# Transformer layer with windowed and memory attention, convolution and routed experts

A Trainium2 kernel in raw Bass, and a series of changes to it. Each change is traced through the code, then its result is given.

Each engine runs its own program, and semaphores alone order them. The first part computes normalisation, projections, windowed and memory attention and a gated convolution; routing then lists tokens for 32 experts, with up to 20 overflow blocks, in blocks of `CAP = 104` rows. For each block the twelve weight tiles pass through a pipeline: Sync loads a chunk of two tiles, the Scalar engine copies a tile into one of four `high_b` buffers, the Vector and GpSimd engines write the remainder into `low_b`, and the Tensor engine multiplies and raises `w_used`. `LEAD = 3` sets how many tiles the split runs ahead of the products. GpSimd gathers token rows into `xg` and adds finished rows into `y_tbl`.

## The inputs

The reference program's inputs, by name, type and shape:

~~~text
x_prompt: float32 [1, 512, 1024]
x_sample: float32 [8, 4, 1024]
mem_prompt: float32 [1, 256, 1024]
cache_win_k: float32 [1, 8, 128, 2, 64]
cache_win_v: float32 [1, 8, 128, 2, 64]
state_conv: float32 [1, 8, 2, 256]
cache_mem_k: float32 [1, 8, 256, 4, 64]
cache_mem_v: float32 [1, 8, 256, 4, 64]
g_attn_norm: float32 [1, 1024]
w_in: float32 [1, 1024, 1792]
conv_w: float32 [1, 3, 256]
attn_sinks: float32 [1, 8]
g_mem_norm: float32 [1, 1024]
w_mem_kv: float32 [1, 1024, 512]
g_mix_out: float32 [1, 1024]
w_out: float32 [1, 1024, 1024]
g_ffn_norm: float32 [1, 1024]
w_router: float32 [1, 1024, 32]
b_router: float32 [1, 32]
w_gate_up: float32 [1, 32, 1024, 2048]
b_gate_up: float32 [1, 32, 2048]
w_down: float32 [1, 32, 1024, 1024]
b_down: float32 [1, 32, 1024]
g_final: float32 [1024]
~~~

## The kernel

This version passes the check below. Parts that the changes do not touch are left out, as marked.

~~~python
from contextlib import ExitStack
import numpy as np
import concourse.bass as bass
from concourse import mybir
F32 = mybir.dt.float32
F32R = mybir.dt.float32r
I32 = mybir.dt.int32
U32 = mybir.dt.uint32
ALU = mybir.AluOpType
ACT = mybir.ActivationFunctionType
AX = mybir.AxisListType
P = 128
D = 1024
KD = D // P
NPR, NB, TS = 512, 8, 4
NSM = NB * TS
NT = NPR + NSM
NTT = 5
HD = 64
WIN = 128
NMEM = 256
NE, TOPK = 32, 4
LIMIT, ALPHA = 7.0, 1.702
EPS = 1e-5
SCALE = HD ** -0.5
ROWS = [P, P, P, P, NSM]
HALF = NT // 2
BIG = -1e30
CAP = 104
EXTRA = 20
UB = 4
NCH = 6
CHW = 4096
HALVES = 2 * NCH
HW = CHW // 2
LEAD = 3
HBUF = 4
POOL_T = (2, 5, 8, 11)
NBUF = NCH + HBUF // 2
assert NE % UB == 0 and EXTRA % UB == 0 and HALVES % HBUF == 0
BLOCKS = -(-NT // CAP)
assert EXTRA >= (NT * TOPK) // CAP
_C = {}
# ... lines 44 to 49 left out
NCONST = _n
# ... lines 51 to 53 left out
    def put(name, v):
        c[:, slice(*_C[name])] = v
# ... lines 56 to 81 left out
def build(nc, x_prompt, x_sample, mem_prompt, cache_win_k, cache_win_v, win_kT, mem_kT, cache_mem_v,
# ... lines 83 to 86 left out
    with ctx:
        const_dram = nc.inline_tensor(constants(), name="shape_constants")
        const_dram = const_dram.ap() if hasattr(const_dram, "ap") else const_dram
        hn_tbl = nc.dram_tensor("hn_tbl", (NT, D), F32, kind="Internal").ap()
        y_tbl = nc.dram_tensor("y_tbl", (NT + CAP, D), F32, kind="Internal").ap()
        def sb(name, w, dt=F32):
            return ctx.enter_context(nc.sbuf_tensor(name, [P, w], dt))
        sems = {}
        def sem(name):
            if name not in sems:
                sems[name] = ctx.enter_context(nc.semaphore(name))
            return sems[name]
        with nc.sbuf_tensor("ring", [P, NBUF * CHW], F32) as ring:
            pass
        with ExitStack() as over:
            raw_b = [over.enter_context(nc.sbuf_tensor(f"raw{q}", [P, CHW], F32)) for q in range(NCH)]
        low_b = [sb(f"low{q}", CHW, F32R) for q in range(NCH)]
        high_b = [sb(f"high{i}", HW, F32R) for i in range(HBUF)]
        with nc.sbuf_tensor("area", [P, 8192 + 13 * NT], F32) as area:
# ... lines 106 to 119 left out
        def c_(name, rows=P):
            a, b = _C[name]
            return cst[0:rows, a:b]
        ident = c_("ident")
        def view(t, off, shape):
            n = int(np.prod(shape))
            names = " ".join(f"d{i}" for i in range(len(shape)))
            ap = t[:, off:off + n]
            if len(shape) == 1:
                return ap
            return ap.rearrange(f"p ({names}) -> p {names}", **{f"d{i}": s for i, s in enumerate(shape)})
        xrow = view(area, 0, [NTT, D])
        memrow = view(area, NTT * D, [2, D])
        junk = view(area, 7 * D, [D])
        wo = view(area, 0, [KD, D])
        zT = view(area, 8192, [13, NT])
        memT = view(area, 8192, [KD, NMEM])
        END = NBUF * CHW
        wi_off = END - KD * 1792
        wi = view(ring, wi_off, [KD, 1792])
        xT0 = view(ring, wi_off - KD * NT, [KD, NT])
        wm = view(ring, wi_off - KD * NT - KD * 512, [KD, 512])
        S_OFF = wi_off - KD * NT - 6144
# ... lines 143 to 151 left out
        ST = view(ring, o + 14464, [256])
# ... lines 153 to 165 left out
        def moe_buf(shape):
            v = view(area, a[0], shape)
            a[0] += int(np.prod(shape))
            return v
        xg = moe_buf([2, D])
        xH, xL, aH, aL = (view(area_r, a[0] + i * KD * CAP, [KD, CAP]) for i in range(4))
        a[0] += 4 * KD * CAP
        gt = moe_buf([2, 512])
        sg = moe_buf([2, 512])
        up = moe_buf([2, 512])
        yrow = moe_buf([2, D])
        hot = moe_buf([2, NTT, CAP])
        NVC = NE + EXTRA + 1
        a_route = a[0]
        posm = moe_buf([NTT, NVC])
        gate = moe_buf([NTT, NVC])
        rv = moe_buf([2, NTT, 3])
        gcol = moe_buf([UB])
        cnt = moe_buf([NE])
        ptab = moe_buf([NVC])
        wk2 = moe_buf([2])
        nbig = max(NTT * TOPK, EXTRA) * NE
        big1, big2, big3 = (view(area, i * nbig, [nbig]) for i in range(3))
        wk = view(area, 4096, [12, 160])
        assert a[0] <= 8192 + 13 * NT, a[0]
        assert 3 * nbig <= 4096
        yf = view(ring, 2 * CHW, [NTT, D])
        jf = view(ring, 2 * CHW + NTT * D, [D])
        gfin = view(ring, 2 * CHW + (NTT + 1) * D, [D])
        kvr = view(ring, CHW, [NTT, 256])
        mkT = view(ring, CHW + 1280, [2, 256])
        mkv = view(ring, CHW + 1792, [2, 512])
        sbias = view(ring, CHW + 2816, [2, 160])
        assert CHW + 2816 + 320 <= S_OFF
        bias_raw = view(ring, 0, [3 * D])
        wr = wr_t[:, :].rearrange("p (k e) -> p k e", k=KD)
        us = us_t[:, :].rearrange("p (c b r) -> p c b r", c=2, b=NB)
        lg = lg_t[:, :].rearrange("p (j e) -> p j e", j=NTT)
        ss7, ms7, rs7 = small[:, 0:7], small[:, 8:15], small[:, 16:23]
# ... lines 205 to 213 left out
        G_ATTN, G_MEM, G_MIX, CONVW, STATE = 0, 8, 16, 24, 30
        psum = ctx.enter_context(nc.psum_tensor("psum", [P, 8 * 512], F32))
        banks = [psum[:, i * 512:(i + 1) * 512] for i in range(8)]
        def wait(eng, name, value):
            if not isinstance(value, int) or value > 0:
                eng.wait_ge(sem(name), value)
        def split(ap, n):
            return ap.rearrange("p (a b) -> p a b", a=n)
        def row_tile(r):
            return (memrow[:, r, :], P) if r < 2 else (xrow[0:ROWS[r - 2], r - 2, :], ROWS[r - 2])
        WCOL = {0: 0, 1: 128, 2: 256, 3: 384, 4: 768, 5: 896, 6: 1536, 7: 1664, 8: 512, 9: 1024, 10: 1152, 11: 1280, 12: 1408}
        Z_FIRST = [8, 0, 1, 2, 3]
        Z_LATER = [[9, 11], [10, 12], [4, 5], [6, 7]]
        Z_ORDER = Z_FIRST + [t for g in Z_LATER for t in g]
        NZ1 = 2 * len(Z_FIRST)
        UNITS = [("swa", n, 8, 256 if n else P) for n in range(4)] + \
                [("mem", n, 4, 256) for n in range(4)] + [("sswa", 0, 2, 160), ("smem", 0, 1, 256)]
        NU = len(UNITS)
        NJ = [3] + [5] * 3 + [3] * 4 + [2, 2]
        JB = [sum(NJ[:i]) for i in range(NU + 1)]
        S_BANK = [0, 0, 0, 0, 0, 2, 0, 2, 0, 2]
        def s_view(i):
            kind, n, nh, w = UNITS[i]
            return Sb[:, i % 2, 0:nh * w].rearrange("p (h k) -> p h k", h=nh)
        def s_psum(i):
            kind, n, nh, w = UNITS[i]
            if kind == "mem":
                return psum[:, S_BANK[i] * 512:(S_BANK[i] + 2) * 512].rearrange("p (h k) -> p h k", k=256)
            return banks[S_BANK[i]][:, 0:nh * w].rearrange("p (h k) -> p h k", h=nh)
        def swa_psum(n, h):
            w = 256 if n else P
            return banks[h // 2][:, (h % 2) * 256:(h % 2) * 256 + w]
        block = ctx.enter_context(nc.Block())
        N_OUT_STORES = 4 + 2 + 2 * NB + 2
        def raw_w(t, part=0, parts=1):
            n = HW // parts
            return view(raw_b[t // 2], (t % 2) * HW + part * n, [n])
        def low_w(t, part=0, parts=1):
            n = HW // parts
            return view(low_b[t // 2], (t % 2) * HW + part * n, [n])
        def high_w(t, part=0, parts=1):
            n = HW // parts
            return view(high_b[t % HBUF], part * n, [n])
        @block.sync
        def _(sp):
            sp.dma_start(memrow, mem_prompt[0].rearrange("(m p) d -> p m d", p=P)).then_inc(sem("ld_mem"), 16)
            for j in range(4):
                sp.dma_start(xrow[:, j, :], x_prompt[0, j * P:(j + 1) * P, :]).then_inc(sem(f"ld_x{j}"), 16)
            sp.dma_start(xrow[0:NSM, 4, :], x_sample.rearrange("b t d -> (b t) d")).then_inc(sem("ld_x4"), 16)
            sp.dma_start(wm, w_mem_kv[0].rearrange("(k p) n -> p k n", p=P)).then_inc(sem("ld_wm"), 16)
            sp.dma_start(wi, w_in.rearrange("(k p) n -> p k n", p=P)).then_inc(sem("ld_wi"), 16)
            def load_chunk(e, q):
                src = w_gate_up[e * 4 + q] if q < 4 else w_down[e * 2 + (q - 4)]
                sp.dma_start(raw_b[q][:, :], src).then_inc(sem(f"chunk{q}"), 16)
            sp.wait_ge(sem("xT_pe"), 14)
            sp.dma_start(wo, w_out.rearrange("(k p) n -> p k n", p=P)).then_inc(sem("ld_wo"), 16)
            sp.wait_ge(sem("bias_low"), 1)
            load_chunk(0, 0)
            sp.wait_ge(sem("mkv_ready"), 2)
            for m in range(2):
                sp.dma_start(o_mkp[0, 0, m * P:(m + 1) * P].rearrange("m h d -> m (h d)"),
                             mkv[:, m, 0:256]).then_inc(sem("st_out"), 16)
                sp.dma_start(o_mvp[0, 0, m * P:(m + 1) * P].rearrange("m h d -> m (h d)"),
                             mkv[:, m, 256:512]).then_inc(sem("st_out"), 16)
            sp.wait_ge(sem("kvr_dve"), 3)
            sp.wait_ge(sem("kvr_act"), 2)
# ... lines 280 to 295 left out
            def load_x(j):
                src = x_prompt[0, j * P:(j + 1) * P, :] if j < 4 else x_sample.rearrange("b t d -> (b t) d")
                sp.dma_start(xr[0:ROWS[j], j % 2, :], src).then_inc(sem(f"ld_xr{j % 2}"), 16)
# ... lines 299 to 303 left out
            for j in range(NTT):
                sp.wait_ge(sem("h_ready"), 2 * (j + 1))
                if j + 2 < NTT:
                    load_x(j + 2)
                sp.dma_start(y_tbl[j * P:j * P + ROWS[j], :], hrow[0:ROWS[j], j % 2, :]).then_inc(sem(f"st_h{j % 2}"), 16)
                sp.wait_ge(sem("hn_ready"), j + 1)
                sp.dma_start(hn_tbl[j * P:j * P + ROWS[j], :], hnr[0:ROWS[j], j % 2, :]).then_inc(sem(f"st_hn{j % 2}"), 16)
            sp.wait_ge(sem("lg_pe"), NTT)
            sp.wait_ge(sem("sq_pe"), NTT)
            for par, n in ((0, 3), (1, 2)):
                sp.wait_ge(sem(f"st_h{par}"), 16 * n)
                sp.wait_ge(sem(f"st_hn{par}"), 16 * n)
            for q in range(4, NCH):
                load_chunk(0, q)
            sp.wait_ge(sem("route_ready"), 1)
            flag = sp.value_load(flag_i[0:1, 0:1], min_val=0, max_val=1)
            def refill(n, q, expert):
                sp.wait_ge(sem("w_used"), n * HALVES + (2 * q + 2 - HALVES))
                load_chunk(expert, q)
            for n in range(1, UB):
# ... lines 324 to 329 left out
            AHEAD = 2
            assert 2 * AHEAD > LEAD
            for q in range(AHEAD):
                e = sp.value_load(eid_i[0:1, 0:1], min_val=0, max_val=NE - 1)
# ... lines 334 to 353 left out
        def _(pool):
            pool.wait_ge(sem("ld_cst"), 16)
            mh = c_("mhalf")
            def low_part(n, t):
                pool.wait_ge(sem("w_high"), n * HALVES + (t + 1))
                nc.gpsimd.tensor_tensor(low_w(t, 1, 2), raw_w(t, 1, 2), high_w(t, 1, 2), ALU.subtract).then_inc(sem("w_low_pool"), 1)
            for r in range(7):
                n = row_tile(r)[1]
                pool.wait_ge(sem("ms_ready"), r + 1)
                nc.gpsimd.tensor_tensor(rs7[0:n, r:r + 1], ms7[0:n, r:r + 1], mh[0:n, 0:1], ALU.pow).then_inc(sem("rs_ready"), 1)
            for i, (kind, n, nh, w) in enumerate(UNITS):
                s = s_view(i)
                pool.wait_ge(sem("rinv_ready"), i + 1)
                ri = rinv[:, 8 * (i % 2):8 * (i % 2) + nh].rearrange("p (h o) -> p h o", o=1).broadcast_to([P, nh, w])
                nc.gpsimd.tensor_tensor(s, s, ri, ALU.mult).then_inc(sem("p_ready"), 1)
            pool.wait_ge(sem("ss3_ready"), 1)
            nc.gpsimd.tensor_tensor(rs3, ss3, mh[:, 0:15], ALU.pow).then_inc(sem("rs3_ready"), 1)
            for j in range(NTT):
                pool.wait_ge(sem("ssh_ready"), j + 1)
                nc.gpsimd.tensor_tensor(rsh[0:ROWS[j], j:j + 1], ssh[0:ROWS[j], j:j + 1], mh[0:ROWS[j], 0:1],
                                        ALU.pow).then_inc(sem("rsh_ready"), 1)
            low_part(0, 2)
            pool.wait_ge(sem("route_ready"), 1)
            pool.dma_start(y_tbl[NT:NT + CAP, :], yrow[0:CAP, 1, :]).then_inc(sem("pad_rows"), 16)
            pool.wait_ge(sem("pad_rows"), 16)
            for par, n in ((0, 3), (1, 2)):
                pool.wait_ge(sem(f"st_h{par}"), 16 * n)
                pool.wait_ge(sem(f"st_hn{par}"), 16 * n)
            bound = pool.alloc_register("bound")
            none = pool.value_load(eid_i[0:1, EXTRA:EXTRA + 1], min_val=0, max_val=0)
            def gather(n, k):
                pool.wait_ge(sem("idx_ready"), n + 1)
                pool.reg_add(bound, none, NT - 1)
                nc.gpsimd.indirect_dma_start(
                    xg[0:CAP, k % 2, :], None, hn_tbl[:, :],
                    bass.IndirectOffsetOnAxis(ap=idx_i[0:CAP, k % UB:k % UB + 1].bitcast(U32), axis=0),
                    bounds_check=bound, oob_is_err=False).then_inc(sem("gathered"), 16)
            def scatter(n, k):
                pool.wait_ge(sem("yrow_ready"), n * 2)
                wait(pool, "scattered", n * 16 - 16)
                pool.reg_add(bound, none, NT + CAP - 1)
                nc.gpsimd.indirect_dma_start(
                    y_tbl[:, :], bass.IndirectOffsetOnAxis(ap=idx_i[0:CAP, (k - 1) % UB:(k - 1) % UB + 1].bitcast(U32), axis=0),
                    yrow[0:CAP, (k - 1) % 2, :], None,
                    bounds_check=bound, oob_is_err=True, compute_op=ALU.add).then_inc(sem("scattered"), 16)
            flag = pool.value_load(flag_i[0:1, 0:1], min_val=0, max_val=1)
            def expert(n, k):
                if not isinstance(n, int) or n > 0:
                    scatter(n, k)
                low_part(n, 5)
                gather(n + 1, k + 1)
                low_part(n, 8)
                low_part(n, 11)
                low_part(n + 1, 2)
            gather(0, 0)
            for u in range(UB):
                expert(u, u)
            with pool.Fori(1, NE // UB) as it:
                for u in range(UB):
                    expert(it * UB + u, u)
            with pool.If(flag > 0):
                with pool.Fori(0, EXTRA // UB) as it:
                    for u in range(UB):
                        expert(it * UB + (NE + u), u)
            last = flag * EXTRA + NE
            scatter(last, 0)
            for j in range(NTT):
                pool.wait_ge(sem("ssf_ready"), j + 1)
                nc.gpsimd.tensor_tensor(rsf[0:ROWS[j], j:j + 1], ssf[0:ROWS[j], j:j + 1], mh[0:ROWS[j], 0:1],
                                        ALU.pow).then_inc(sem("rsf_ready"), 1)
        @block.scalar
        def _(ac):
# ... lines 426 to 444 left out
            ac.wait_ge(sem("ld_b"), 32)
            nc.scalar.copy(bias_r[0:2 * NE, :], bias_raw[0:2 * NE]).then_inc(sem("bias_high"), 1)
            for m in range(2):
                ac.wait_ge(sem("mkv_pe"), m + 1)
                nc.scalar.copy(mkv[:, m, :], banks[5 + m][:, :]).then_inc(sem("mkv_ready"), 1)
            ac.wait_ge(sem("mkT_pe"), 1)
            nc.scalar.copy(view(ring, CHW + 1280, [512]), banks[7][:, :]).then_inc(sem("mkT_ready"), 1)
            def z_odd(i):
                ac.wait_ge(sem("z_pe"), 2 * i + 2)
                bank = (2 * i + 1) % 8 if 2 * i < NZ1 else 7
                nc.scalar.copy(zT[:, Z_ORDER[i], HALF:NT], banks[bank][:, 0:HALF]).then_inc(sem("z_act"), 1)
            for i in range(len(Z_FIRST)):
                z_odd(i)
            for j in (1, 3):
                c0 = P if j < 3 else 0
                ac.wait_ge(sem("kvr_pe"), j + 1)
                nc.scalar.copy(kvr[0:ROWS[j], j, c0:256], banks[(NZ1 + j) % 8][0:ROWS[j], c0:256]).then_inc(sem("kvr_act"), 1)
            def softmax_exp(i):
                kind, n, nh, w = UNITS[i]
# ... lines 464 to 474 left out
            def move_out(i):
                kind, n, nh, w = UNITS[i]
                for k in range(NJ[i] - 1):
                    ac.wait_ge(sem("job_pe"), JB[i] + k + 1)
                    bank = banks[4 + (JB[i] + k) % 2]
                    if kind == "swa":
                        g, half = (k, 1) if n == 0 else (k // 2, k % 2)
                        nc.scalar.copy(pT[:, g * 2 + half, :], bank[:, :]).then_inc(sem("job_out"), 1)
                    elif kind == "mem":
                        nc.scalar.copy(pT[:, k, :], bank[:, :]).then_inc(sem("job_out"), 1)
                    elif kind == "sswa":
                        nc.scalar.copy(pT[:, 0, 0:256], bank[:, 0:256])
                        nc.scalar.copy(pT[0:32, 1, 0:256], bank[0:32, 256:512]).then_inc(sem("job_out"), 1)
                    else:
                        nc.scalar.copy(pT[:, 0, 0:256], bank[:, 0:256]).then_inc(sem("job_out"), 1)
                k = JB[i + 1] - 1
                ac.wait_ge(sem("job_pe"), k + 1)
                bank = banks[4 + k % 2]
                if kind == "swa":
                    nc.scalar.copy(zT[:, 0:4, n * P:(n + 1) * P], split(bank[:, :], 4)).then_inc(sem("job_out"), 1)
                elif kind == "mem":
                    nc.scalar.copy(zT[:, 6:8, n * P:(n + 1) * P], split(bank[:, 0:256], 2)).then_inc(sem("job_out"), 1)
                elif kind == "sswa":
                    for g in range(2):
                        rows = slice(g * HD, (g + 1) * HD)
                        src = bank[rows, 0:256].rearrange("p (b v g t) -> p v b g t", b=NB, v=2, g=4)[:, g]
                        dst = zT[rows, 0:4, NPR:NT].rearrange("p g (b t) -> p b g t", b=NB)
                        last = nc.scalar.copy(dst, src)
                    last.then_inc(sem("job_out"), 1)
                else:
                    for g in range(2):
                        rows = slice(g * HD, (g + 1) * HD)
                        src = bank[rows, 0:P].rearrange("p (b c v t) -> p v b c t", b=NB, c=2, v=2)[:, g]
                        dst = zT[rows, 6:8, NPR:NT].rearrange("p c (b t) -> p b c t", b=NB)
                        last = nc.scalar.copy(dst, src)
                    last.then_inc(sem("job_out"), 1)
            zi = len(Z_FIRST)
# ... lines 512 to 521 left out
            for t in range(8):
                nc.scalar.activation(sq[:, t, :], zT[:, t, :], ACT.Square).then_inc(sem("sq_ready"), 1)
            for j in range(NTT):
                n = ROWS[j]
                ac.wait_ge(sem("h_ready"), 2 * (j + 1))
                wait(ac, "ssh_raw", j)
                nc.scalar.activation(junk_h[0:n], hrow[0:n, j % 2, :], ACT.Square, accum_out=ssh[0:n, j:j + 1]).then_inc(sem("ssh_raw"), 1)
            ac.wait_ge(sem("lgm_ready"), 1)
            e_in = wk[:, 0, :]
            nc.scalar.activation(wk[:, 1, :], e_in, ACT.Exp).then_inc(sem("gexp_ready"), 1)
            ac.wait_ge(sem("route_ready"), 1)
            flag = ac.value_load(flag_i[0:1, 0:1], min_val=0, max_val=1)
            def high_part(n, t):
                ac.wait_ge(sem(f"chunk{t // 2}"), n * 16 + 16)
                wait(ac, "w_used", n * HALVES + (t - HBUF + 1))
                nc.scalar.copy(high_w(t), raw_w(t)).then_inc(sem("w_high"), 1)
            def y_rows(n, k):
                ac.wait_ge(sem("w_used"), n * HALVES)
                wait(ac, "scattered", n * 16 - 32)
                for half in range(2):
                    nc.scalar.activation(yrow[0:CAP, (k - 1) % 2, half * 512:(half + 1) * 512], banks[4 + half][0:CAP, :],
                                         ACT.Copy, scale=gcol[0:CAP, (k - 1) % UB:(k - 1) % UB + 1]).then_inc(sem("yrow_ready"), 1)
            def gate_sigmoid(n, fh):
                ac.wait_ge(sem("gate_ready"), n * 2 + (fh + 1))
                wait(ac, "act_ready", n * 2 + (fh - 1))
                nc.scalar.activation(sg[0:CAP, fh, :], gt[0:CAP, fh, :], ACT.Sigmoid, scale=ALPHA).then_inc(sem("sig_ready"), 1)
            def act_high(n, fh):
                ac.wait_ge(sem("act_pe"), n * 2 + (fh + 1))
                nc.scalar.copy(aH[:, 4 * fh:4 * fh + 4, :], split(banks[6 + fh][:, 0:4 * CAP], 4)).then_inc(sem("act_high"), 1)
            def x_high(n):
                for half in range(2):
                    ac.wait_ge(sem("xg_pe"), n * 2 + (half + 1))
                    nc.scalar.copy(xH[:, 4 * half:4 * half + 4, :], split(banks[half][:, 0:4 * CAP], 4)).then_inc(sem("x_high"), 1)
            def expert(n, k):
                for t in range(HALVES):
                    if t == 0 and (not isinstance(n, int) or n > 0):
                        y_rows(n, k)
                    if t in (4, 8):
                        gate_sigmoid(n, (t - 4) // 4)
                    if t in (6, 10):
                        act_high(n, (t - 6) // 4)
                    if t == 10:
                        x_high(n + 1)
                    high_part(n + (t + LEAD) // HALVES, (t + LEAD) % HALVES)
            ac.wait_ge(sem("lg_pe"), NTT)
            ac.wait_ge(sem("sq_pe"), NTT)
            for par, n in ((0, 3), (1, 2)):
                ac.wait_ge(sem(f"st_h{par}"), 16 * n)
                ac.wait_ge(sem(f"st_hn{par}"), 16 * n)
            for t in range(LEAD):
                high_part(0, t)
            x_high(0)
# ... lines 574 to 592 left out
        def _(dv):
            chain = [0]
            def link(ins):
                chain[0] += 1
                ins.then_inc(sem("dve_chain"), 1)
                dv.wait_ge(sem("dve_chain"), chain[0])
# ... lines 599 to 601 left out
            def vec(off, n):
                return vecs[:, off:off + n].rearrange("p (k o) -> p k o", o=1)
            def ms(r):
                n = row_tile(r)[1]
                dv.wait_ge(sem("ss_ready"), r + 1)
                v.tensor_scalar(ms7[0:n, r:r + 1], ss7[0:n, r:r + 1], 1.0 / D, EPS, ALU.mult, ALU.add).then_inc(sem("ms_ready"), 1)
            def norm(r):
                ap, n = row_tile(r)
                dv.wait_ge(sem("rs_ready"), r + 1)
                v.tensor_scalar(ap, ap, rs7[0:n, r:r + 1], None, ALU.mult).then_inc(sem("xn_ready"), 1)
            def rows_T(r):
                n = row_tile(r)[1]
                for half in range(2):
                    dv.wait_ge(sem("xT_pe"), 2 * r + half + 1)
                    ks = slice(half * 4, half * 4 + 4)
                    dst = memT[:, ks, r * P:(r + 1) * P] if r < 2 else xT0[:, ks, (r - 2) * P:(r - 2) * P + n]
                    g = vec((G_MEM if r < 2 else G_ATTN) + half * 4, 4).broadcast_to([P, 4, n])
                    src = split(banks[2 * (r % 2) + half][:, :], 4)[:, :, 0:n]
                    v.tensor_tensor(dst, src, g, ALU.mult).then_inc(sem("xT_ready"), 1)
# ... lines 621 to 637 left out
            def z_even(i):
                dv.wait_ge(sem("z_pe"), 2 * i + 1)
                bank = (2 * i) % 8 if 2 * i < NZ1 else 6
                v.tensor_copy(zT[:, Z_ORDER[i], 0:HALF], banks[bank][:, 0:HALF]).then_inc(sem("z_dve"), 1)
            for i in range(len(Z_FIRST)):
                z_even(i)
            for j in (0, 2, 4):
                c0 = P if j < 3 else 0
                dv.wait_ge(sem("kvr_pe"), j + 1)
                v.tensor_copy(kvr[0:ROWS[j], j, c0:256], banks[(NZ1 + j) % 8][0:ROWS[j], c0:256]).then_inc(sem("kvr_dve"), 1)
            def scores(i):
                kind, n, nh, w = UNITS[i]
# ... lines 650 to 663 left out
                if kind in ("swa", "sswa"):
                    sk = slice(0, 8) if kind == "swa" else slice(8, 10)
                    link(v.tensor_tensor(mx[:, 0:nh], mx[:, 0:nh], sink8[:, sk], ALU.max))
                    link(v.tensor_scalar(negm[:, par:par + nh], mx[:, 0:nh], -SCALE, None, ALU.mult))
                    v.tensor_tensor(sarg[:, par:par + nh], negm[:, par:par + nh], sink[:, sk], ALU.add).then_inc(sem("negm_ready"), 1)
                else:
                    v.tensor_scalar(negm[:, par:par + nh], mx[:, 0:nh], -SCALE, None, ALU.mult).then_inc(sem("negm_ready"), 1)
            def denominators(i):
                kind, n, nh, w = UNITS[i]
                a_, b_ = 8 * (i % 2), 8 * (i % 2) + nh
                dv.wait_ge(sem("exp_ready"), i + 1)
                if kind in ("swa", "sswa"):
                    link(v.tensor_tensor(rsum[:, a_:b_], rsum[:, a_:b_], esum[:, a_:b_], ALU.add))
                v.reciprocal(rinv[:, a_:b_], rsum[:, a_:b_]).then_inc(sem("rinv_ready"), 1)
# ... lines 678 to 693 left out
            def conv_gate(c):
                v.tensor_tensor(zT[:, 4 + c, :], zT[:, 4 + c, :], zT[:, 11 + c, :], ALU.mult).then_inc(sem("conv_done"), 1)
            def diagonals():
                dv.wait_ge(sem("z_pe"), 26)
                link(v.memset(qbd, 0.0))
                link(v.memset(mqbd, 0.0))
                for g in range(2):
                    rows = slice(g * HD, (g + 1) * HD)
                    v.tensor_copy(qbd[rows, :, g, :].rearrange("p b (g t) -> p b g t", g=4),
                                  zT[rows, 0:4, NPR:NT].rearrange("p g (b t) -> p b g t", b=NB))
                    v.tensor_copy(mqbd[rows, :, :, g * 4:(g + 1) * 4], zT[rows, 6:8, NPR:NT].rearrange("p c (b t) -> p c b t", b=NB))
                v.tensor_copy(ul[:, :, 0:2], zT[:, 9:11, NPR - 2:NPR])
                v.tensor_copy(ul[:, :, 2:18].rearrange("p c (b r) -> p c b r", b=NB), us[:, :, :, 4:6]).then_inc(sem("diag_ready"), 1)
# ... lines 707 to 750 left out
            def h_rows(j):
                n, par = ROWS[j], j % 2
                dv.wait_ge(sem(f"ld_xr{par}"), 16 * (j // 2 + 1))
                if j >= 2:
                    dv.wait_ge(sem(f"st_h{par}"), 16 * (j // 2))
                for half in range(2):
                    cols = slice(half * 512, (half + 1) * 512)
# ... lines 758 to 766 left out
            def h_norm(j):
                n, par = ROWS[j], j % 2
                if j >= 2:
                    dv.wait_ge(sem(f"st_hn{par}"), 16 * (j // 2))
                dv.wait_ge(sem("ssh_raw"), j + 1)
                v.tensor_scalar(ssh[0:n, j:j + 1], ssh[0:n, j:j + 1], 1.0 / D, EPS, ALU.mult, ALU.add).then_inc(sem("ssh_ready"), 1)
                dv.wait_ge(sem("rsh_ready"), j + 1)
                if j == 0:
                    dv.wait_ge(sem("ld_gffn"), 16)
                v.scalar_tensor_tensor(out=hnr[0:n, par, :], in0=hrow[0:n, par, :], scalar=rsh[0:n, j:j + 1], in1=gffn[0:n],
                                       op0=ALU.mult, op1=ALU.mult).then_inc(sem("hn_ready"), 1)
            def h_T(j):
                n, par = ROWS[j], j % 2
                for half in range(2):
                    dv.wait_ge(sem("hT_pe"), 2 * j + half + 1)
                    v.tensor_copy(hnT[:, par, half * 4:half * 4 + 4, 0:n],
                                  split(banks[6 + half][:, :], 4)[:, :, 0:n]).then_inc(sem("hT_ready"), 1)
                dv.wait_ge(sem("lg_pe"), j + 1)
                v.tensor_tensor(lg[0:n, j, :], banks[6][0:n, 0:NE], brt[0:n, :], ALU.add).then_inc(sem("lg_ready"), 1)
# ... lines 786 to 803 left out
            def b3(ap, shape):
                return ap.broadcast_to(shape)
# ... lines 806 to 839 left out
            with dv.If(flag > 0):
# ... lines 841 to 878 left out
                link(v.tensor_reduce(ptab[:, NE:NE + EXTRA], tmp, AX.X, ALU.add))
                skipped = chain[0] - c0
            with dv.Else():
                v.memset(eid_i[:, 0:EXTRA], 0).then_inc(sem("dve_chain"), skipped)
# ... lines 883 to 890 left out
            def hot_slots(n, k):
                wait(dv, "info_pe", n - 1)
                wait(dv, "w_used", (n - 2) * HALVES + 9)
                v.tensor_copy(rv[:, k % 2, :, 1:2], gate[:, :, bass.ds(n, 1)])
                v.tensor_copy(pick_r[0:2 * NE, (k % 2) * CAP:(k % 2 + 1) * CAP], ptab[0:2 * NE, bass.ds(n, 1)].broadcast_to([2 * NE, CAP]))
                v.tensor_tensor(hot[:, k % 2], c_("slot").rearrange("p (o s) -> p o s", o=1).broadcast_to([P, NTT, CAP]),
                                posm[:, :, bass.ds(n, 1)].broadcast_to([P, NTT, CAP]), ALU.is_equal).then_inc(sem("hot_ready"), 1)
            def slot_info(n, k):
                dv.wait_ge(sem("info_pe"), n + 1)
                wait(dv, "scattered", n * 16 - 48)
                info = banks[6][0:CAP, 416:419]
                free, t = wk2[0:CAP, 0:1], wk2[0:CAP, 1:2]
                v.tensor_scalar(free, info[:, 2:3], -1.0, 1.0, ALU.mult, ALU.add).then_inc(sem("in_a"), 1)
                v.tensor_copy(gcol[0:CAP, k % UB:k % UB + 1], info[:, 1:2])
                dv.wait_ge(sem("in_a"), n + 1)
                v.scalar_tensor_tensor(out=t, in0=free, scalar=c_("pad")[0:CAP], in1=info[:, 0:1], op0=ALU.mult, op1=ALU.add).then_inc(sem("in_b"), 1)
                dv.wait_ge(sem("in_b"), n + 1)
                v.tensor_copy(idx_i[0:CAP, k % UB:k % UB + 1], t).then_inc(sem("idx_ready"), 1)
            def x_low(n):
                for half in range(2):
                    hs = slice(half * 4, half * 4 + 4)
                    dv.wait_ge(sem("x_high"), n * 2 + (half + 1))
                    v.tensor_tensor(xL[:, hs, :], split(banks[half][:, 0:4 * CAP], 4), xH[:, hs, :], ALU.subtract).then_inc(sem("x_low"), 1)
            def act_low(n, fh):
                hs = slice(fh * 4, fh * 4 + 4)
                dv.wait_ge(sem("act_high"), n * 2 + (fh + 1))
                v.tensor_tensor(aL[:, hs, :], split(banks[6 + fh][:, 0:4 * CAP], 4), aH[:, hs, :], ALU.subtract).then_inc(sem("act_low"), 1)
            def low_part(n, t):
                parts = 1 if t in POOL_T else 2
                dv.wait_ge(sem("w_high"), n * HALVES + (t + 1))
                for part in range(parts):
                    last = v.tensor_tensor(low_w(t, part, 2), raw_w(t, part, 2), high_w(t, part, 2), ALU.subtract)
                last.then_inc(sem("w_low"), 1)
            def swiglu(n, fh):
                m = n * 2 + fh
                g, u = gt[0:CAP, fh, :], up[0:CAP, fh, :]
                dv.wait_ge(sem("w_used"), n * HALVES + 4 * fh + 4)
                v.tensor_scalar(g, banks[2 * fh][0:CAP, :], LIMIT, None, ALU.min).then_inc(sem("gate_ready"), 1)
                wait(dv, "act_pe", m - 1)
                v.tensor_scalar(u, banks[2 * fh + 1][0:CAP, :], LIMIT, -LIMIT, ALU.min, ALU.max).then_inc(sem("up_ready"), 1)
                dv.wait_ge(sem("gate_ready"), m + 1)
                dv.wait_ge(sem("up_ready"), m + 1)
                v.scalar_tensor_tensor(out=u, in0=u, scalar=1.0, in1=g, op0=ALU.add, op1=ALU.mult).then_inc(sem("prod_ready"), 1)
                dv.wait_ge(sem("prod_ready"), m + 1)
                dv.wait_ge(sem("sig_ready"), m + 1)
                v.tensor_tensor(u, u, sg[0:CAP, fh, :], ALU.mult).then_inc(sem("act_ready"), 1)
            def expert(n, k):
                for t in range(HALVES):
                    if t == 0:
                        hot_slots(n + 1, k + 1)
                    if t == 2:
                        slot_info(n + 1, k + 1)
                    if t in (4, 8):
                        swiglu(n, (t - 4) // 4)
                    if t in (6, 10):
                        act_low(n, (t - 6) // 4)
                    if t == 10:
                        x_low(n + 1)
                    low_part(n + (t + LEAD) // HALVES, (t + LEAD) % HALVES)
            hot_slots(0, 0)
            slot_info(0, 0)
            for t in range(LEAD):
                low_part(0, t)
            x_low(0)
            for u in range(UB):
                expert(u, u)
            with dv.Fori(1, NE // UB) as it:
                for u in range(UB):
                    expert(it * UB + u, u)
            with dv.If(flag > 0):
                with dv.Fori(0, EXTRA // UB) as it:
                    for u in range(UB):
                        expert(it * UB + (NE + u), u)
            dv.wait_ge(sem("ld_gf"), 16)
# ... lines 965 to 972 left out
        def _(pe):
# ... lines 974 to 995 left out
            last.then_inc(sem("mkT_pe"), 1)
            pe.wait_ge(sem("ld_wi"), 16)
            pe.wait_ge(sem("xT_ready"), 14)
            def w_tile(t, k):
                return wi[:, k, WCOL[t]:WCOL[t] + P]
            def z_half(i, half):
                job = 2 * i + half
# ... lines 1003 to 1059 left out
            def job_bank(j):
                if j >= 2:
                    pe.wait_ge(sem("job_out"), j - 1)
                return banks[4 + j % 2]
# ... lines 1064 to 1212 left out
            def info(n, k):
                pe.wait_ge(sem("hot_ready"), n + 1)
                wait(pe, "act_low", n * 2 - 3)
                for j in range(NTT):
                    last = mm(banks[6][0:CAP, 416:419], hot[:, k % 2, j, :], rv[:, k % 2, j, :], start=(j == 0), stop=(j == NTT - 1))
                last.then_inc(sem("info_pe"), 1)
            def x_rows(n, k):
                pe.wait_ge(sem("gathered"), n * 16 + 16)
                wait(pe, "up_ready", n * 2 - 1)
                for half in range(2):
                    for q in range(4):
                        kk = half * 4 + q
                        last = tr(banks[half][:, q * CAP:(q + 1) * CAP], xg[0:CAP, k % 2, kk * P:(kk + 1) * P], ident[0:CAP, 0:CAP])
                    last.then_inc(sem("xg_pe"), 1)
            def act_rows(n, fh):
                pe.wait_ge(sem("act_ready"), n * 2 + (fh + 1))
                if fh == 0:
                    pe.wait_ge(sem("idx_ready"), n + 2)
                for q in range(4):
                    last = tr(banks[6 + fh][:, q * CAP:(q + 1) * CAP], up[0:CAP, fh, q * P:(q + 1) * P], ident[0:CAP, 0:CAP])
                last.then_inc(sem("act_pe"), 1)
            def split_done(n, t):
                pe.wait_ge(sem("w_low"), n * HALVES + (t + 1))
                if t in POOL_T:
                    pe.wait_ge(sem("w_low_pool"), n * len(POOL_T) + (POOL_T.index(t) + 1))
            def products(bank, high, low, wh, wl, stop):
                mm(bank, high, wh, start=False, stop=False)
                mm(bank, low, wh, start=False, stop=False)
                return mm(bank, high, wl, start=False, stop=stop)
            def expert(n, k):
                pick = pick_r[0:2 * NE, (k % 2) * CAP:(k % 2 + 1) * CAP]
                for t in range(8):
                    q = t // 2
                    bank = banks[q][0:CAP, :]
                    if t == 0:
                        pe.wait_ge(sem("x_low"), n * 2 + 2)
                    if t == 4:
                        wait(pe, "up_ready", n * 2)
                    if t % 2 == 0:
                        mm(bank, pick, bias_r[0:2 * NE, q * 512:(q + 1) * 512], start=True, stop=False)
                    split_done(n, t)
                    wh, wl = split(high_w(t), 4), split(low_w(t), 4)
                    for i in range(4):
                        kk = (t % 2) * 4 + i
                        last = products(bank, xH[:, kk, :], xL[:, kk, :], wh[:, i, :], wl[:, i, :], kk == KD - 1)
                    last.then_inc(sem("w_used"), 1)
                    if t == 1:
                        info(n + 1, k + 1)
                    if t == 5:
                        act_rows(n, 0)
                wait(pe, "yrow_ready", n * 2)
                for dh in range(2):
                    mm(banks[4 + dh][0:CAP, :], pick, bias_r[0:2 * NE, 2048 + dh * 512:2048 + (dh + 1) * 512], start=True, stop=False)
                for t in range(8, HALVES):
                    f0 = (t - 8) * 2
                    if f0 % 4 == 0:
                        pe.wait_ge(sem("act_low"), n * 2 + (f0 // 4 + 1))
                    split_done(n, t)
                    wh, wl = split(high_w(t), 2), split(low_w(t), 2)
                    for i in range(2):
                        for dh in range(2):
                            cols = slice(dh * 512, (dh + 1) * 512)
                            last = products(banks[4 + dh][0:CAP, :], aH[:, f0 + i, :], aL[:, f0 + i, :], wh[:, i, cols], wl[:, i, cols],
                                            f0 + i == KD - 1)
                    last.then_inc(sem("w_used"), 1)
                    if t == 9:
                        act_rows(n, 1)
                        x_rows(n + 1, k + 1)
            info(0, 0)
            x_rows(0, 0)
            for u in range(UB):
                expert(u, u)
            with pe.Fori(1, NE // UB) as it:
                for u in range(UB):
                    expert(it * UB + u, u)
            with pe.If(flag > 0):
                with pe.Fori(0, EXTRA // UB) as it:
                    for u in range(UB):
                        expert(it * UB + (NE + u), u)
def laid_out(x):
    cols = lambda a: a.reshape(-1, P).T
    heads = lambda a: a.reshape(2, 4, HD, -1).transpose(1, 0, 2, 3).reshape(512, -1)
    w_in, w_out, g_mix = x["w_in"][0], x["w_out"][0], x["g_mix_out"][0]
    return {
        "x_prompt": x["x_prompt"], "x_sample": x["x_sample"], "mem_prompt": x["mem_prompt"],
        "cache_win_k": x["cache_win_k"], "cache_win_v": x["cache_win_v"],
# ... lines 1299 to 1301 left out
        "vectors": np.concatenate([cols(x["g_attn_norm"]), cols(x["g_mem_norm"]),
                                   cols(np.concatenate([heads(g_mix[:512, None])[:, 0], g_mix[512:]])),
                                   cols(x["conv_w"]), cols(x["state_conv"])], axis=1),
        "w_in": np.concatenate([heads(w_in.T[:512]).T, w_in[:, 512:]], axis=1),
        "attn_sinks": x["attn_sinks"], "w_mem_kv": x["w_mem_kv"],
        "w_out": np.concatenate([heads(w_out[:512]), w_out[512:]], axis=0),
# ... lines 1308 to 1314 left out
_OUTS = [(1, NPR, D), (NB, TS, D), (1, 1, WIN, 2, HD), (1, 1, WIN, 2, HD), (1, 1, 2, 256), (1, 1, NMEM, 4, HD),
         (1, 1, NMEM, 4, HD), (1, NB, WIN, 2, HD), (1, NB, WIN, 2, HD), (1, NB, 2, 256)]
def kernel(**inputs):
# ... lines 1318 to 1321 left out
    for name, a in laid_out({k: np.asarray(v) for k, v in inputs.items()}).items():
        a = np.ascontiguousarray(a)
        arrays[f"in_{name}"] = a
        args.append(nc.dram_tensor(f"in_{name}", a.shape, mybir.dt.from_np(a.dtype), kind="ExternalInput").ap())
    for i, shape in enumerate(_OUTS):
        args.append(nc.dram_tensor(f"out_{i}", shape, F32, kind="ExternalOutput").ap())
    build(nc, *args)
    r = run_bass_kernel_spmd(nc, [arrays], core_ids=[0])
    return tuple(r.results[0][f"out_{i}"] for i in range(len(_OUTS)))
~~~

## The check

Each version is built for the chip and then run in the instruction-level simulator with its race detector on. The run must end, and the outputs must be finite and agree with the reference within bounds. A version can fail by a data race (a PSUM bank conflict among them), a semaphore race, a deadlock, NaN or inf, wrong values, a read of memory that it has not written, or a refusal by the build. The simulator fills memory that was never written with NaN and refuses most reads of bytes that still belong to an earlier tile.

## Change 1, to the kernel above

~~~diff
--- before.py
+++ after.py
@@ -934,6 +934,8 @@
                 dv.wait_ge(sem("prod_ready"), m + 1)
                 dv.wait_ge(sem("sig_ready"), m + 1)
                 v.tensor_tensor(u, u, sg[0:CAP, fh, :], ALU.mult).then_inc(sem("act_ready"), 1)
+            def ahead(t):
+                return {7: (), 8: (10, 11), 9: (), 10: (12, 13)}.get(t, (t + LEAD,))
             def expert(n, k):
                 for t in range(HALVES):
                     if t == 0:
@@ -946,7 +948,8 @@
                         act_low(n, (t - 6) // 4)
                     if t == 10:
                         x_low(n + 1)
-                    low_part(n + (t + LEAD) // HALVES, (t + LEAD) % HALVES)
+                    for lead in ahead(t):
+                        low_part(n + lead // HALVES, lead % HALVES)
             hot_slots(0, 0)
             slot_info(0, 0)
             for t in range(LEAD):
@@ -1274,9 +1277,10 @@
                             cols = slice(dh * 512, (dh + 1) * 512)
                             last = products(banks[4 + dh][0:CAP, :], aH[:, f0 + i, :], aL[:, f0 + i, :], wh[:, i, cols], wl[:, i, cols],
                                             f0 + i == KD - 1)
+                        if t == 9 and i == 0:
+                            act_rows(n, 1)
                     last.then_inc(sem("w_used"), 1)
                     if t == 9:
-                        act_rows(n, 1)
                         x_rows(n + 1, k + 1)
             info(0, 0)
             x_rows(0, 0)
~~~

The change makes the Vector engine issue its `low_part` calls through `ahead`, grouping tiles 10–11 at step 8 and 12–13 at step 10, and moves `act_rows(n, 1)` between the two product groups of step 9. Two things are to be checked: whether the `w_low`, `act_ready` and `xg_pe` waits form no cycle, and whether the transposes leave the open sums in `banks[4]` and `banks[5]` intact.

The Vector prologue makes tiles 0 to 2. `ahead` then gives 3 to 9 at steps 0 to 6, 10 and 11 at step 8, 12 and 13 at step 10, and 14 at step 11: twelve per expert, ascending, so tile t still brings `w_low` to 12n + t + 1. Inside step 9 the Tensor engine has raised `w_used` to 12n + 9. Its wait for `act_ready` 2n + 2 needs `swiglu(n, 1)`, which opens Vector step 8 and asks for `w_used` 12n + 8 and for `gate_sigmoid(n, 1)`; the Scalar engine gets there after `high_part(n, 10)`, which asks for 12n + 7. Within the expert loop `xg_pe` is awaited only in Scalar step 10, and tiles 10 and 11 depend on neither it nor `act_low(n, 1)`. No wait points back.

`act_rows(n, 1)` writes 416 columns of `banks[7]`. The Trainium skill's PSUM page says that opening a group clears written bits only in the 2 KiB bank of its output, so the sums in `banks[4]` and `banks[5]` keep accumulating. `last` inside `act_rows` is local, so `w_used` still rides on the final product.

Verdict: it passes the check.

Result: the version passed the check.

## Change 2, on top of change 1

~~~diff
--- before.py
+++ after.py
@@ -948,8 +948,7 @@
                         act_low(n, (t - 6) // 4)
                     if t == 10:
                         x_low(n + 1)
-                    for lead in ahead(t):
-                        low_part(n + lead // HALVES, lead % HALVES)
+                    low_part(n + (t + LEAD) // HALVES, (t + LEAD) % HALVES)
             hot_slots(0, 0)
             slot_info(0, 0)
             for t in range(LEAD):
~~~

The change returns the Vector engine's `expert` loop to one `low_part` per step at distance `LEAD`, leaving `ahead` defined but uncalled and `act_rows(n, 1)` inside step 9. Two things are to be checked: whether `act_ready` can reach `n * 2 + 2` while the Tensor engine waits mid-step, and whether the transposes into `banks[7]` leave the open sums in `banks[4]` and `banks[5]` intact.

At the inner wait of step 9 the Tensor engine has finished tiles 0 to 8, so `w_used` stands at 12n + 9. The Vector engine now makes tile 10 in step 7, before `swiglu(n, 1)`. That tile needs `w_high` 12n + 11, and the Scalar engine's `high_part(n, 10)` asks, besides its chunk, for `w_used` 12n + 7. `swiglu(n, 1)` asks for 12n + 8, for `act_pe` 2n, and for `sig_ready` 2n + 2 from Scalar step 8. Step 6 on both engines needs `act_pe` 2n + 1, raised by `act_rows(n, 0)` after step 5. All of this precedes the wait, so `act_ready` reaches 2n + 2.

The group in `banks[4]` and `banks[5]` is opened once by the `pick` products with `start=True`; every later product has `start=False` and relies on those banks' written bits. The transposes land in `banks[7]`, a separate 2 KiB bank, and touch none of those bits. For n > 0 the previous contents of `banks[7]` are already read: step 10 of the previous expert awaited `act_low` 2n, which itself follows `act_high`.

Verdict: it passes the check.

Result: the version passed the check.

## Change 3, on top of change 1

~~~diff
--- before.py
+++ after.py
@@ -1277,10 +1277,9 @@
                             cols = slice(dh * 512, (dh + 1) * 512)
                             last = products(banks[4 + dh][0:CAP, :], aH[:, f0 + i, :], aL[:, f0 + i, :], wh[:, i, cols], wl[:, i, cols],
                                             f0 + i == KD - 1)
-                        if t == 9 and i == 0:
-                            act_rows(n, 1)
                     last.then_inc(sem("w_used"), 1)
                     if t == 9:
+                        act_rows(n, 1)
                         x_rows(n + 1, k + 1)
             info(0, 0)
             x_rows(0, 0)
~~~

The change moves `act_rows(n, 1)` back after the products of step 9, ahead of `x_rows`, and keeps the Vector engine's `low_part` order given by `ahead`. Two things are to be checked: whether `ahead` yields every tile once and in the order that `split_done` counts on `w_low`, and whether `act_low(n, 1)` and `x_low(n + 1)` can complete before the Tensor engine needs later tiles.

`range(LEAD)` makes tiles 0 to 2. `ahead` adds 3 to 9 at steps 0 to 6, then 10 and 11, then 12 and 13, then 14; `lead // HALVES` moves the last three to expert n + 1. Each trip adds twelve to `w_low` in ascending order, so the count 12n + t + 1 in `split_done` means tile t.

After step 9 the Tensor engine has raised `w_used` to 12n + 10. `act_rows(n, 1)` awaits `act_ready` 2n + 2 from `swiglu(n, 1)`, which Vector step 8 runs before tiles 10 and 11. `x_rows` awaits the gather for n + 1, whose indices come from Vector step 2, and `up_ready` 2n + 1 from step 4. `act_pe` and `xg_pe` then release `act_high` and `x_high` in Scalar step 10; the Scalar tiles before it ask for `w_used` 12n + 9 or less. Those two release `act_low(n, 1)` and `x_low(n + 1)`. Tensor steps 10 and 11 need tiles 10 and 11, already made or free to be made in Vector step 8, and the GpSimd half of tile 11 awaits `w_high` 12n + 12, which the Scalar engine raises in step 8; tiles 12 and 13 serve only the next expert.

Verdict: it passes the check.

Result: the version passed the check.
